# A change to a kernel

A Trainium2 kernel in Tile. Each change is traced through the code before it is run; then its result is given, and at the end why.

## The reference

~~~python
import jax, jax.numpy as jnp
from jax import lax
import numpy as np
D_MODEL = 2048
BATCH = 1
SEQ = 256
DEPTH = 2
HEAD_DIM = 128
ROPE_THETA = 10000.0
BLOCK_Q = 128
EPS = 1e-6
NEG_INF = -1e30
A_HEADS = 8
A_KV_HEADS = 2
IDX_HEADS = 16
IDX_DIM = 128
IDX_TOPK = 256
CONV_CH = 1024
CONV_WIDTH = 31
C_HEADS = 8
N_BRANCH = 3
A_WIDTH = A_HEADS * HEAD_DIM
A_KV_WIDTH = A_KV_HEADS * HEAD_DIM
C_WIDTH = C_HEADS * HEAD_DIM
SPLITS = (A_WIDTH, A_KV_WIDTH, A_KV_WIDTH, A_WIDTH,
          IDX_HEADS * IDX_DIM, IDX_DIM, IDX_HEADS,
          2 * CONV_CH, CONV_CH,
          C_WIDTH, C_WIDTH, C_WIDTH, C_WIDTH,
          N_BRANCH * D_MODEL)
IN_WIDTH = sum(SPLITS)
kernel_name = "hybrid_dsa_conformer_stickbreak_block"
def rms_norm(x, w):
    xf = x.astype(jnp.float32)
    y = xf * lax.rsqrt(jnp.mean(xf * xf, axis=-1, keepdims=True) + EPS)
    return (y * w.astype(jnp.float32)).astype(x.dtype)
def layer_norm(x, w, b):
    xf = x.astype(jnp.float32)
    mu = jnp.mean(xf, axis=-1, keepdims=True)
    var = jnp.mean(jnp.square(xf - mu), axis=-1, keepdims=True)
    y = (xf - mu) * lax.rsqrt(var + EPS)
    return (y * w.astype(jnp.float32) + b.astype(jnp.float32)).astype(x.dtype)
def rope_tables(seq, dim):
    inv = 1.0 / (ROPE_THETA ** (jnp.arange(0, dim, 2, dtype=jnp.float32) / dim))
    ang = jnp.arange(seq, dtype=jnp.float32)[:, None] * inv[None, :]
    return jnp.cos(ang), jnp.sin(ang)
def apply_rope(x, cos, sin):
    half = x.shape[-1] // 2
    xf = x.astype(jnp.float32)
    x1, x2 = xf[..., :half], xf[..., half:]
    c, s = cos[None, :, None, :], sin[None, :, None, :]
    return jnp.concatenate([x1 * c - x2 * s, x2 * c + x1 * s], axis=-1).astype(x.dtype)
def split_points():
    return [int(o) for o in np.cumsum(np.array(SPLITS))[:-1]]
def dsa_attention(q, k, v, qi, ki, wi, top_k):
    b, s, h, dh = q.shape
    g = h // A_KV_HEADS
    gather = jax.vmap(lambda arr, ids: arr[ids])
    outs = []
    for start in range(0, s, BLOCK_Q):
        end = start + BLOCK_Q
        tq = start + jnp.arange(BLOCK_Q)
        causal = jnp.arange(end)[None, :] <= tq[:, None]
        rel = jnp.einsum('bthd,bsd->bhts', qi[:, start:end].astype(jnp.float32), ki[:, :end].astype(jnp.float32))
        score = jnp.einsum('bhts,bth->bts', jax.nn.relu(rel), wi[:, start:end].astype(jnp.float32))
        score = jnp.where(causal[None], score, NEG_INF)
        kk = min(top_k, end)
        _, idx = lax.top_k(score, kk)
        valid = idx <= tq[None, :, None]
        ks = gather(k, idx)
        vs = gather(v, idx)
        qb = q[:, start:end].reshape(b, BLOCK_Q, A_KV_HEADS, g, dh)
        logits = jnp.einsum('btcgd,btncd->btcgn', qb.astype(jnp.float32), ks.astype(jnp.float32)) * (dh ** -0.5)
        logits = jnp.where(valid[:, :, None, None, :], logits, NEG_INF)
        p = jax.nn.softmax(logits, axis=-1)
        o = jnp.einsum('btcgn,btncd->btcgd', p.astype(v.dtype), vs)
        outs.append(o.reshape(b, BLOCK_Q, h * dh))
    return jnp.concatenate(outs, axis=1)
def stick_breaking_attention(q, k, v):
    b, s, h, dh = q.shape
    outs = []
    for start in range(0, s, BLOCK_Q):
        end = start + BLOCK_Q
        tq = start + jnp.arange(BLOCK_Q)
        strict = (jnp.arange(end)[None, :] < tq[:, None])[None, None]
        z = jnp.einsum('bthd,bshd->bhts', q[:, start:end].astype(jnp.float32), k[:, :end].astype(jnp.float32)) * (dh ** -0.5)
        log_beta = jax.nn.log_sigmoid(z)
        log_keep = jnp.where(strict, jax.nn.log_sigmoid(-z), 0.0)
        after = lax.cumsum(log_keep, axis=3, reverse=True) - log_keep
        a = jnp.where(strict, jnp.exp(log_beta + after), 0.0)
        o = jnp.einsum('bhts,bshd->bthd', a.astype(v.dtype), v[:, :end])
        outs.append(o.reshape(b, BLOCK_Q, h * dh))
    return jnp.concatenate(outs, axis=1)
def conformer_conv(u, conv_w, conv_b, ln_w, ln_b):
    a, gt = jnp.split(u, 2, axis=-1)
    y = a * jax.nn.sigmoid(gt)
    y = lax.conv_general_dilated(y, conv_w.astype(y.dtype), window_strides=(1,),
                                 padding=[(CONV_WIDTH - 1, 0)],
                                 dimension_numbers=('NWC', 'WIO', 'NWC'),
                                 feature_group_count=CONV_CH) + conv_b
    y = layer_norm(y, ln_w, ln_b)
    return jax.nn.silu(y)
def hybrid_layer(x, norm_w, w_in, conv_w, conv_b, cln_w, cln_b, w_a_out, w_b_out, w_c_out, w_out, cos, sin, top_k):
    b, s, _ = x.shape
    h = rms_norm(x, norm_w)
    proj = h @ w_in
    (qa, ka, va, za, qi, ki, wi, ub, zb, qc, kc, vc, zc, gates) = jnp.split(proj, split_points(), axis=-1)
    qa = apply_rope(qa.reshape(b, s, A_HEADS, HEAD_DIM), cos, sin)
    ka = apply_rope(ka.reshape(b, s, A_KV_HEADS, HEAD_DIM), cos, sin)
    va = va.reshape(b, s, A_KV_HEADS, HEAD_DIM)
    qi = apply_rope(qi.reshape(b, s, IDX_HEADS, IDX_DIM), cos, sin)
    ki = apply_rope(ki.reshape(b, s, 1, IDX_DIM), cos, sin)[:, :, 0]
    wi = wi * (IDX_HEADS ** -0.5) * (IDX_DIM ** -0.5)
    y_a = (dsa_attention(qa, ka, va, qi, ki, wi, top_k) * jax.nn.silu(za)) @ w_a_out
    y_b = (conformer_conv(ub, conv_w, conv_b, cln_w, cln_b) * jax.nn.silu(zb)) @ w_b_out
    qc = qc.reshape(b, s, C_HEADS, HEAD_DIM)
    kc = kc.reshape(b, s, C_HEADS, HEAD_DIM)
    vc = vc.reshape(b, s, C_HEADS, HEAD_DIM)
    y_c = (stick_breaking_attention(qc, kc, vc) * jax.nn.silu(zc)) @ w_c_out
    g = jax.nn.sigmoid(gates).reshape(b, s, N_BRANCH, D_MODEL)
    merged = g[:, :, 0] * y_a + g[:, :, 1] * y_b + g[:, :, 2] * y_c
    return x + merged @ w_out
def setup_inputs(seed: int = 0) -> dict:
    key = jax.random.key(seed)
    ks = jax.random.split(key, 14)
    f32 = jnp.float32
    nrm = lambda k, shape, scale: jax.random.normal(k, shape, f32) * scale
    return {
        "x": nrm(ks[0], (BATCH, SEQ, D_MODEL), 1.0),
        "norm_w": 1.0 + nrm(ks[1], (DEPTH, D_MODEL), 0.02),
        "w_in": nrm(ks[2], (DEPTH, D_MODEL, IN_WIDTH), D_MODEL ** -0.5),
        "conv_w": nrm(ks[3], (DEPTH, CONV_WIDTH, 1, CONV_CH), CONV_WIDTH ** -0.5),
        "conv_b": nrm(ks[4], (DEPTH, CONV_CH), 0.01),
        "conv_ln_w": 1.0 + nrm(ks[5], (DEPTH, CONV_CH), 0.02),
        "conv_ln_b": nrm(ks[6], (DEPTH, CONV_CH), 0.01),
        "w_a_out": nrm(ks[7], (DEPTH, A_WIDTH, D_MODEL), A_WIDTH ** -0.5),
        "w_b_out": nrm(ks[8], (DEPTH, CONV_CH, D_MODEL), CONV_CH ** -0.5),
        "w_c_out": nrm(ks[9], (DEPTH, C_WIDTH, D_MODEL), C_WIDTH ** -0.5),
        "w_out": nrm(ks[10], (DEPTH, D_MODEL, D_MODEL), (2.0 * D_MODEL) ** -0.5),
        "final_norm_w": 1.0 + nrm(ks[11], (D_MODEL,), 0.02),
    }
def reference(x, norm_w, w_in, conv_w, conv_b, conv_ln_w, conv_ln_b, w_a_out, w_b_out, w_c_out, w_out, final_norm_w):
    seq = x.shape[1]
    top_k = min(IDX_TOPK, seq // 4)
    cos, sin = rope_tables(seq, HEAD_DIM)
    for i in range(DEPTH):
        x = hybrid_layer(x, norm_w[i], w_in[i], conv_w[i], conv_b[i], conv_ln_w[i], conv_ln_b[i],
                         w_a_out[i], w_b_out[i], w_c_out[i], w_out[i], cos, sin, top_k)
    return rms_norm(x, final_norm_w)
_drawn_inputs = setup_inputs
def setup_inputs(seed=0):
    import zlib
    import numpy as np
    out = dict(_drawn_inputs(seed))
    spreads = {}
    factors = {'norm_w': 4.499, 'conv_b': 8.0, 'conv_ln_w': 8.0, 'conv_ln_b': 8.0, 'final_norm_w': 2.91}
    for name, (base, spread) in spreads.items():
        noise = np.random.default_rng([zlib.crc32(name.encode()), seed]).standard_normal(out[name].shape)
        drawn = base * np.exp(spread * noise) if base else spread * noise
        out[name] = __import__('jax').numpy.asarray(drawn.astype(out[name].dtype))
    for name, factor in factors.items():
        out[name] = (out[name] * factor).astype(out[name].dtype)
    return out
~~~

## The kernel

This version passes the check below. Parts that the changes do not touch are left out, as marked.

~~~python
from contextlib import ExitStack, contextmanager, nullcontext
from functools import partial
import concourse.bass as bass
import concourse.tile as tile
from concourse import mybir
from concourse._compat import with_exitstack
F32 = mybir.dt.float32
F32R = mybir.dt.float32r
AF = mybir.ActivationFunctionType
ALU = mybir.AluOpType
AX = mybir.AxisListType
P = 128
S = 256
NT = S // P
D = 2048
KD = D // P
CW = 1024
KC = CW // P
# ... lines 19 to 21 left out
TOPK = 64
TAPS = 31
PRE = 2
LATER = 10
# ... lines 26 to 41 left out
def trunk(ctx: ExitStack, tc: tile.TileContext, x, w_in, xt, w_a, w_b, w_c, w_out,
# ... lines 43 to 45 left out
    wp = ctx.enter_context(tc.tile_pool(name="weights", bufs=1))
# ... lines 47 to 49 left out
    ap = ctx.enter_context(tc.tile_pool(name="acc", bufs=2, space=bass.MemoryType.PSUM))
    mp = ctx.enter_context(tc.tile_pool(name="mm", bufs=2, space=bass.MemoryType.PSUM))
# ... lines 52 to 74 left out
    def slot(dt=F32):
        return sp.tile([P, KC, S], dt, tag="s8", bufs=13, name=nm("s8"))
# ... lines 77 to 82 left out
    def parts(n):
        return [slot(F32R).rearrange("p (k w) t -> p k w t", w=2) for _ in range(n // 4)]
    class Lazy(list):
        def __init__(self, n, make):
            super().__init__([None] * n)
            self.make = make
        def __getitem__(self, i):
            if super().__getitem__(i) is None:
                self[i] = self.make()
            return super().__getitem__(i)
    def part(b, i, k, n=1, ts=slice(0, S)):
        return b[k // 4][:, k % 4:k % 4 + n, i, ts]
# ... lines 95 to 98 left out
    def split_at(b, k, n, src, ts=slice(0, S)):
        split(hi(b, k, n, ts), lo(b, k, n, ts), src)
    def mm_tile():
        return mp.tile([P, 1024], F32, tag="mm", name=nm("mm"))
    def acc_tile():
        return ap.tile([P, 2, 512], F32, tag="acc", name=nm("acc"))
    def t4():
        return tp.tile([P, 1024], F32, tag="t4", bufs=4, name=nm("t4"))
    def ev():
        return tp.tile([P, 512], F32, tag="ev", bufs=3, name=nm("ev"))
    def small(w=16, bufs=8):
        return tp.tile([P, w], F32, tag=f"sm{w}", bufs=bufs, name=nm("sm"))
# ... lines 111 to 153 left out
    def drain(after):
# ... lines 155 to 170 left out
    def load_unit(w, k0, kn, segs, dst=None):
        n = sum(c for _, c in segs)
        raw = wp.tile([P, kn, n], F32, tag="raw", bufs=4, name=nm("raw"))
        if dst is None:
            dst = (wp.tile([P, kn, n], F32R, tag=t, bufs=3, name=nm(t)) for t in ("wh", "wl"))
# ... lines 176 to 205 left out
    def mult(o, lhsT, rhs, start, stop):
        newest[0] = nc.tensor.matmul(o, lhsT, rhs, start=start, stop=stop, skip_group_check=True)
        return newest[0]
    def chunk_T(w, c0, n, act, nk):
        acc = acc_tile()
        nf = n // P
        ku = min(8, 1024 // n)
        for k0 in range(0, nk, ku):
            wh, wl = unit(w, k0, ku, [(c0, n)])
            for k in range(ku):
                both = act[(k0 + k) // 4][:, (k0 + k) % 4]
                for f in range(nf):
                    mult(acc[:, f, :].rearrange("p (w t) -> p w t", w=2), wh[:, k, f * P:(f + 1) * P],
                         both, k0 + k == 0, False)
            for k in range(ku):
                for f in range(nf):
                    mm = mult(acc[:, f, :S], wl[:, k, f * P:(f + 1) * P], hi(act, k0 + k)[:, 0, :],
                              False, k0 + k == nk - 1)
            background(mm)
        return acc[:, :nf, :]
    def away(srcs, tmp, offset=None):
# ... lines 227 to 230 left out
        with tc.high_priority(offset=offset):
            for t, src in enumerate(srcs):
# ... lines 233 to 240 left out
    def turned(srcs, use, later=LATER, tmp=None, offset=None, least=None):
        n = len(srcs)
        if tmp is None:
            tmp = tp.tile([P, n * 512], F32, tag="zt", bufs=1, name=nm("zt"))
        c = srcs[0].shape[1]
        z = away([v.rearrange("p (k e) -> p k e", e=P) for v in srcs], tmp[:, :n * c], offset)
        def rest():
            y = tp.tile([P, n * 512], F32, tag="zy", bufs=1, name=nm("zy"))
            y = y[:, :n * c].rearrange("p (u k i) -> p u k i", u=n * 4, i=32)
            back(z, y)
            yield later - 2 if least is None else max(least, c0 + later - count[0])
            yield from use(y)
        c0 = count[0]
        pending.append([c0 + 2, rest()])
# ... lines 255 to 258 left out
    def chunk_F(w, c0, act, nk, use, later=LATER):
        turned(chunk_N(w, [(c0, 512)], act, nk), use, later)
    def total(acc, dst):
        with tc.high_priority():
            nt = acc.shape[2] // 2
            nc.scalar.copy(dst, acc[:, :, nt:])
            nc.vector.tensor_add(dst, acc[:, :, :nt], dst)
    def summed(acc):
        nf = acc.shape[1]
        v = ev()[:, :nf * acc.shape[2] // 2]
        v3 = v.rearrange("p (f t) -> p f t", f=nf)
        total(acc, v3)
        return v, v3
    def chunk_first(act, units, accs=None, ks=(0, KD)):
        acc = accs or token_accs()
        for k0 in range(*ks, 2):
            ks, between, *at = units(k0)
            order = [(n, u) for n in range(3) for u in ks]
            if between:
                order = [(n, u) for u in ks for n in range(2)] + [(2, u) for u in ks]
            for m, (n, (k, w_)) in enumerate(order):
# ... lines 280 to 282 left out
                for t in range(NT):
                    mm = mult(acc[t], part(act, i, k, 1, slice(t * P, (t + 1) * P))[:, 0, :], w_[j],
                              k == 0 and n == 0, k == KD - 1 and n == 2)
            background(mm)
        return acc
    opened = []
    def opens(acc):
        if any(acc is v for v in opened):
            return False
        opened.append(acc)
        return True
    def token_products(accs, n, w_, act, k0, ku, nk, ts, banks=False):
        for i, j in ((0, 0), (1, 0), (0, 1)):
            for t, acc in zip(ts, accs):
                for k in range(ku):
                    a = part(act, i, k0 + k, 1, slice(t * P, (t + 1) * P))[:, 0, :]
                    mm = mult(acc[:, :n], a, w_[j][:, k, :], opens(acc) if banks else k0 + k == 0 and i == 0 and j == 0,
                              k0 + k == nk - 1 and j == 1)
        return mm
    def token_accs():
        acc = acc_tile()
        return [acc[:, t, :] for t in range(NT)]
    def chunk_N(w, segs, act, nk, ku=2, accs=None, ks=None, banks=False):
        n = sum(c for _, c in segs)
        if accs is None:
            accs = token_accs()
        for k0 in range(*(ks or (0, nk)), ku):
            background(token_products(accs, n, unit(w, k0, ku, segs), act, k0, ku, nk, range(NT), banks))
        return accs
    class Unit:
        size, before, early, more, now, after = 1, (), (), (), (), ()
        def __init__(self, load, products):
            self.load, self.products = load, products
    def plain(w, c0, act, k0, accs, nk, banks=False, ts=range(NT)):
        def products(u):
            return token_products(accs(), 512, u[1:], act, k0, 2, nk, ts, banks)
        def load():
            u = load_unit(w, k0, 2, [(c0, 512)])
            count[0] -= 1
            return u
        return Unit(load, products)
    def halves(tiles):
        return [v[:, i * 512:(i + 1) * 512] for v in tiles for i in range(2)]
    def quarters(v):
        v = v.rearrange("p (k a) t -> p k (a t)", a=2)
        return [v[:, i, :] for i in range(4)]
    def forms(v):
# ... lines 330 to 341 stand in the diff
            return w[k * P:(k + 2) * P, c0 + n * 512:c0 + (n + 1) * 512].rearrange("(k p) c -> p k c", p=P)
        def fetch(b):
            v = slot().rearrange("p (k a) t -> p k (a t)", a=2)
            with tc.high_priority():
                for h in range(2):
                    held[b, h] = v[:, h * 2:h * 2 + 2, :]
                    nc.sync.dma_start(held[b, h], block(b, h))
        def add(h, to, b):
            nc.vector.tensor_add(held[to, h], held[to, h], held[b, h])
        def sub(h, b, a, k0, t, bank):
            ts = slice(t * P, (t + 1) * P)
            def load():
                if (b, h) not in held:
                    k, n = (int(i) - 1 for i in b)
                    u = load_unit(w, k * 4 + h * 2, 2, [(c0 + n * 512, 512)])
                    count[0] -= 1
                    held[b, h] = u[0]
                    return u
                return (held[b, h], *(wp.tile([P, 2, 512], F32R, tag=v, bufs=3, name=nm(v)) for v in ("wh", "wl")))
# ... lines 361 to 368 stand in the diff
            return u
        def grow(h, to, b):
# ... lines 371 to 398 stand in the diff
        def ahead(n):
            if n + 4 < len(units):
                for f in units[n + 4].before:
                    f()
                got[n + 4] = units[n + 4].load()
            with tc.high_priority():
                if 0 <= n + 3 < len(units):
                    for f in units[n + 3].early:
                        f()
            if 0 <= n + 2 < len(units):
                high(got[n + 2])
                low(got[n + 2])
                with tc.high_priority():
                    for f in units[n + 2].more:
                        f()
        for n in range(-4, 0):
            ahead(n)
        for n, u in enumerate(units):
            ahead(n)
            count[0] += u.size
            run_tails(count[0])
            mm = u.products(got.pop(n))
            with tc.high_priority():
                for f in u.now:
                    f()
                for f in u.after:
                    tasks.insert(0, f)
                if u.size == 1 and tasks:
                    tasks.pop(0)()
            background(mm)
        with tc.high_priority():
            for f in tasks:
                f()
    def rsqrt_mean(ssum, n, buf=None):
        w_ = ssum.shape[-1]
        if buf is None:
            buf = small(8)[:, :4 * w_]
        m, r, a, b = (buf[:, i * w_:(i + 1) * w_] for i in range(4))
        with tc.high_priority(offset=URGENT):
            nc.scalar.activation(r, ssum, AF.Sqrt, scale=1.0 / n, bias=eps)
            nc.vector.tensor_scalar(m, ssum, 1.0 / n, EPS, op0=ALU.mult, op1=ALU.add)
            nc.vector.reciprocal(r, r)
            nc.vector.tensor_mul(a, r, r)
            nc.vector.scalar_tensor_tensor(b, m, -0.5, a, op0=ALU.mult, op1=ALU.mult)
            nc.vector.scalar_tensor_tensor(r, b, 1.5, r, op0=ALU.add, op1=ALU.mult)
        return r
    def warm_sqrt():
        d = small(1)
        tc.keep_in_program_order(nc.scalar.activation(d, eps, AF.Sqrt))
    def diag_cols(r):
        h, l = pair(S)
        with tc.high_priority(offset=URGENT):
            for t in range(NT):
                ts, rt = slice(t * P, (t + 1) * P), r[:, t:t + 1]
                nc.vector.tensor_scalar(h[:, ts], ident, rt, None, op0=ALU.mult)
                nc.vector.scalar_tensor_tensor(l[:, ts], ident, rt, h[:, ts].bitcast(F32), op0=ALU.mult, op1=ALU.subtract)
        return h, l
    def split(h, l, src):
        nc.scalar.copy(h, src)
# ... lines 458 to 460 left out
    def rope_F(dst, y):
        k = y.shape[2]
        s = t4()[:, :k * S].rearrange("p (u k i) -> p u k i", k=k, i=32)
        nc.scalar.copy(s[0:64], y[64:128])
        nc.scalar.copy(s[64:128], y[0:64])
        yield 1
# ... lines 467 to 470 left out
        nc.vector.tensor_add(blocks(dst), by_feature(y), by_feature(s))
    def rope(acc, *dsts):
        a, a3 = summed(acc)
        nh, nt = a3.shape[1:]
        sw = ev()[:, :nh * nt]
        with tc.high_priority():
            nc.scalar.copy(sw[0:64, :], a[64:128, :])
            nc.scalar.copy(sw[64:128, :], a[0:64, :])
# ... lines 479 to 482 left out
            for dst in dsts:
                two = isinstance(dst, tuple)
                e = o + (dst[0] if two else dst).shape[2]
                if two:
                    nc.vector.tensor_add(a3[:, :, o:e], a3[:, :, o:e], s3[:, :, o:e])
                    split(*dst, a3[:, :, o:e])
                else:
                    nc.vector.tensor_add(dst, a3[:, :, o:e], s3[:, :, o:e])
                o = e
    def sigmoid_of(y):
        sg = t4().rearrange("p (u k i) -> p u k i", k=4, i=32)
        nc.scalar.activation(sg, y, AF.Sigmoid)
        return sg
    def gate(c0, o, b, w, hx, done=None):
        def use(k, y):
            sg = sigmoid_of(y)
            yield 1
            while done is not None and done.count(k // 4) < NT:
                advance(stages[0])
            nc.vector.tensor_mul(y, y, sg)
            nc.vector.tensor_mul(y, y, blocks(o[:, k:k + 4, :]).rearrange("p k u i -> p u k i"))
            split(blocks(hi(b, k, 4)), blocks(lo(b, k, 4)), by_feature(y))
        for k in range(0, KC, 4):
            chunk_F(w, c0 + k * P, hx, KD, partial(use, k), LATER + 2 if k else LATER - 1)
    def tap(yT, cv, pr, c, q):
        wq = pr[:, P_CW + c * TAPS + q:P_CW + c * TAPS + q + 1]
        o = cv[:, c, :]
        if q == 0:
            nc.vector.tensor_scalar(o, yT[:, c, 0:S], wq, pr[:, P_CB + c:P_CB + c + 1], op0=ALU.mult, op1=ALU.add)
        else:
            nc.vector.scalar_tensor_tensor(o, yT[:, c, q:q + S], wq, o, op0=ALU.mult, op1=ALU.add)
    def x_squares(xc, ssq, q, ts, offset=URGENT):
        n = xc[0].shape[-1]
        sq = ev()
        with tc.high_priority(offset=offset):
            for xt, t in zip(xc, ts):
                nc.scalar.activation(sq[:, :n], xt, AF.Square, accum_out=ssq[:, t, q:q + 1])
    def x_parts_F(xn, k, nw, y):
        xT, ux = xn
        xs = xT[k // KC][:, k % KC:k % KC + 4, :]
# ... lines 523 to 544 left out
    ssq = None
    for layer in range(DEPTH):
# ... lines 547 to 551 left out
        hx = parts(KD)
# ... lines 553 to 555 left out
        with tc.manual_schedule(engines={nc.vector.engine}), ExitStack() as order:
# ... lines 557 to 611 left out
            def next_unit(k0):
                _, wh, wl = ready.pop(0)
# ... lines 614 to 699 left out
            def early(k0):
# ... lines 701 to 738 left out
        def taps(j, yT=yT, cv=cv, pr=pr):
# ... lines 740 to 744 left out
            while ops:
                n = 1 + (len(waiting) % 3 > 0)
                waiting.append([4, ops[:n]])
# ... lines 748 to 812 left out
        for h in range(0, NIH, 4):
            if h == NIH - 4:
                key_index_values()
            acc = acc_tile()
            low_ = mm_tile().rearrange("p (f t) -> p f t", f=4)[:, :, :S - TOPK]
            for k0 in range(0, KD, 2):
# ... lines 819 to 825 left out
                for k in range(2):
                    kk = k0 + k
                    for f in range(4):
                        mm = mult(low_[:, f, :], wl[:, k, f * P:(f + 1) * P], hi(hx, kk)[:, 0, TOPK:],
# ... lines 830 to 912 left out
        def attend(t, cs, qaT=qaT, roped=roped, kaT=kaT, qk=qk, va=va, bias=bias, attended=attended):
# ... lines 914 to 916 left out
            while True:
# ... lines 918 to 920 left out
                yield min(wait, 6)
# ... lines 922 to 942 left out
            mx, sm = small(nh), small(nh)
# ... lines 944 to 984 left out
        for j in range(2):
            a = chunk_N(w, [(O_VC + j * 512, 512)], hx, KD)
            for t in range(NT):
                with tc.high_priority():
                    nc.scalar.copy(vcr[:, t, j * 512:(j + 1) * 512], a[t])
# ... lines 990 to 995 left out
        def stick(h0, stuck=stuck, qcT=qcT, kcT=kcT, vcr=vcr, diag=diag):
# ... lines 997 to 1002 left out
            yield 2
            pss = [mm_tile() for _ in range(2)]
            for h in range(4):
                for n, (i, j) in enumerate(((0, 0), (0, 1), (1, 0))):
# ... lines 1007 to 1012 left out
            for ps in pss:
                nk, lb = t4(), t4()
# ... lines 1015 to 1021 left out
                nc.vector.scalar_tensor_tensor(nk[:, :768], ps[:, :768], 0.0, nk[:, :768],
                                               op0=ALU.max, op1=ALU.add)
                for d in diag(nk):
                    nc.vector.tensor_mul(d, d, smask2)
                pairs.append((nk, lb))
            pr_ = pair(768)
            split(*pr_, pairs[0][0][:, :768])
            yield 11
            for nk, lb in pairs:
                if nk is not pairs[0][0]:
                    pr_ = pair(768)
                    split(*pr_, nk[:, :768])
                    yield 4
                pc = mm_tile()
                for i, v in enumerate(pr_):
                    nc.tensor.matmul(pc[:, :512], upper_r, v[:, :512], start=i == 0, stop=False)
                for i, v in enumerate(pr_):
                    nc.tensor.matmul(pc[:, :512].rearrange("p (h t) -> p h t", h=2)[:, :, P:S], ones_r,
                                     v[:, 512:768].rearrange("p (h t) -> p h t", h=2), start=False, stop=i == 1)
                for i, v in enumerate(pr_):
# ... lines 1042 to 1046 left out
            yield 2
# ... lines 1048 to 1050 left out
            with behind():
                split(*vp, vcr[:, 0, h0 * P:(h0 + 4) * P])
                for g, (_, lb) in enumerate(pairs):
                    split(*(v[:, g * 512:(g + 1) * 512] for v in wp_), lb[:, :512])
            yield 3
            po = mm_tile()
            for q in range(4):
                for n, (i, j) in enumerate(((0, 0), (0, 1), (1, 0))):
# ... lines 1059 to 1065 left out
            nc.scalar.copy(qcT[:, h0:h0 + 4, :], po.rearrange("p (h t) -> p h t", h=4))
            stuck.extend([h0 // 4] * NT)
            yield 1
        def sticks(stick=stick):
            for h0 in range(0, NH, 4):
                yield from stick(h0)
        start(sticks())
        def mean_parts(v):
            h, l = pair(S)
            nc.scalar.activation(h, v, AF.Copy, scale=1.0 / CW)
            nc.vector.scalar_tensor_tensor(l, v, 1.0 / CW, h.bitcast(F32), op0=ALU.mult, op1=ALU.subtract)
            return h, l
        def summed_parts(ps, vs):
            for i, v in enumerate(vs):
                nc.tensor.matmul(ps, ones_r, v, start=i == 0, stop=i == 1)
        def conv_norm(cv=cv, pr=pr):
            work = t4()
            red = [work[:, i * S:(i + 1) * S] for i in range(4)]
            sums = red[2:]
            for i in range(2):
                nc.vector.tensor_reduce(red[i], cv[:, i * 4:i * 4 + 4, :].rearrange("p c t -> p t c"), op=ALU.add, axis=AX.X)
            nc.vector.tensor_add(red[0], red[0], red[1])
            vs = mean_parts(red[0])
            yield 3
            ps = mm_tile()
            summed_parts(ps[:, :S], vs)
            for i in range(2):
                cs = cv[:, i * 4:i * 4 + 4, :]
                nc.vector.tensor_sub(cs, cs, heads(ps[:, :S], 4))
                sq = t4()
                nc.scalar.activation(sq.rearrange("p (c t) -> p c t", c=4), cs, AF.Square)
                nc.vector.tensor_reduce(sums[i], sq.rearrange("p (c t) -> p t c", c=4), op=ALU.add, axis=AX.X)
            nc.vector.tensor_add(sums[0], sums[0], sums[1])
            vs = mean_parts(sums[0])
            yield 6
            ps = mm_tile()
            summed_parts(ps[:, :S], vs)
            r = rsqrt_mean(ps[:, :S], 1, t4())
            for i in range(2):
                cs = cv[:, i * 4:i * 4 + 4, :]
                nc.vector.tensor_mul(cs, cs, heads(r, 4))
                sg = t4()
                for c in range(4):
                    cc = i * 4 + c
                    lw, lb = pr[:, P_LW + cc:P_LW + cc + 1], pr[:, P_LB + cc:P_LB + cc + 1]
                    nc.scalar.activation(sg[:, c * S:(c + 1) * S], cs[:, c, :], AF.Sigmoid, bias=lb, scale=lw)
                    nc.vector.tensor_scalar(cs[:, c, :], cs[:, c, :], lw, lb, op0=ALU.mult, op1=ALU.add)
                nc.vector.tensor_mul(cs, cs, sg.rearrange("p (c t) -> p c t", c=4))
# ... lines 1114 to 1126 stand in the diff
            if b == 0:
                nc.vector.tensor_mul(dst, y[t], sg[t])
            else:
                nc.vector.tensor_mul(sg[t], y[t], sg[t])
                nc.vector.tensor_add(dst, dst, sg[t])
        for b in (0, 2):
            gx = ga if b == 0 else gc
            for j in range(4):
                if b == 0 and j == 3:
                    gc = parts(KC)
                    gate(O_ZC, qcT, gc, w, hx, stuck)
                if b == 2 and j == 2:
                    flush()
                    start(conv_norm())
                if b == 2 and j == 3:
                    finish()
                    gb = parts(KC)
                    gate(O_ZB, cv, gb, w, hx)
# ... lines 1145 to 1151 stand in the diff
                sg = [ev() for _ in range(NT)]
                with tc.high_priority():
                    for t in range(NT):
                        nc.scalar.activation(sg[t], g[t], AF.Sigmoid)
                if j == 0:
                    settle()
                y = chunk_N((w_a, w_c)[b // 2][layer], [(j * 512, 512)], gx, KC)
# ... lines 1159 to 1219 stand in the diff
            xc = t4()[:, :NT * n].rearrange("p (t d) -> p t d", t=NT)
            with tc.high_priority():
                if layer == 0:
                    nc.sync.dma_start(xc, xin[:, :, c0:c0 + n])
                else:
                    nc.sync.dma_start(xc, x1[:, :, c0:c0 + n].rearrange("t p d -> p t d"))
            return xc
        def emit_x(xc, accs, q, c0, ts):
            n = xc.shape[-1]
            with tc.high_priority(offset=URGENT):
                for a_, t in zip(accs, ts):
                    nc.vector.tensor_add(xc[:, t, :], a_, xc[:, t, :])
            sq = ev()
# ... lines 1233 to 1247 stand in the diff
        def arrive(q):
# ... lines 1249 to 1269 stand in the diff
            us = stretch(q, *ks)
            us[0].before = [partial(ask, q)]
# ... lines 1272 to 1288 stand in the diff
        with tc.high_priority(offset=URGENT):
            nc.vector.reduce_sum(known, ssq[:, :, :3], axis=AX.X)
            nc.vector.tensor_scalar(half, known, -0.5 / D, -0.5 * EPS, op0=ALU.mult, op1=ALU.add)
            nc.vector.tensor_scalar(known, known, 1.0 / D, EPS, op0=ALU.mult, op1=ALU.add)
        c0, n = 1536, 512
        xc = residual(c0, n)
        accs = acc[3]
        oh, ol = ([slot(F32R).rearrange("p (k a) t -> p k (a t)", a=2) for _ in range(2)] for _ in range(2))
        for k0 in range(0, KC, 2):
            ks = slice(k0 % 4, k0 % 4 + 2)
            unit(w_out[layer], KC + k0, 2, [(c0, n)], dst=(oh[k0 // 4][:, ks, :], ol[k0 // 4][:, ks, :]))
        for t in range(NT):
            m, r, b = (small(1) for _ in range(3))
            kn, hf, ss = known[:, t:t + 1], half[:, t:t + 1], ssq[:, t, 3:4]
            if t < NT - 1:
                for h in range(2):
                    token_products([accs[t]], n, (oh[h], ol[h]), mx, KC + h * 4, 4, KD, [t])
                emit_x(xc, [accs[t]], 3, c0, [t])
            else:
                token_products([accs[t]], n, (oh[0], ol[0]), mx, KC, 4, KD, [t])
                token_products([accs[t]], n, (oh[1], ol[1]), mx, KC + 4, 2, KD - 2, [t])
                with tc.high_priority(offset=URGENT):
                    nc.vector.tensor_add(xc[:, t, :], accs[t], xc[:, t, :])
                sa, kn, hf = (small(1) for _ in range(3))
                sq = ev()
                for j, (pt, s_) in enumerate(((mm_tile(), sa), (mm_tile(), ss))):
                    js = slice(j * 256, (j + 1) * 256)
                    for q, (i, v) in enumerate(((0, oh), (1, oh), (0, ol))):
                        for k in range(2):
                            mult(pt[:, :256], part(mx, i, KD - 2 + k, 1, slice(t * P, (t + 1) * P))[:, 0, :],
                                 v[1][:, 2 + k, js], q == 0 and k == 0, q == 2 and k == 1)
                    with tc.high_priority(offset=URGENT):
# ... lines 1321 to 1331 stand in the diff
                nc.vector.reciprocal(r, r)
                nc.vector.tensor_scalar(b, r, r, m, op0=ALU.mult, op1=ALU.mult)
                nc.vector.scalar_tensor_tensor(r, b, 1.5, r, op0=ALU.add, op1=ALU.mult)
                for j0, j1, eng in ((0, 256, nc.sync), (1536, D, nc.scalar), (256, 896, nc.sync), (896, 1536, nc.sync)):
                    js = slice(j0, j1)
                    if eng is nc.scalar:
                        nc.scalar.mul(xfr[t][:, js], xfr[t][:, js], r)
                    else:
                        nc.vector.tensor_scalar(xfr[t][:, js], xfr[t][:, js], r, None, op0=ALU.mult)
                    eng.dma_start(out[t * P:(t + 1) * P, js], xfr[t][:, js])
def _constants(nw, params):
    import numpy as np
    c = np.zeros((P, C_END), np.float32)
    c[:, C_NW:C_ID] = nw.reshape(P, -1)
    c[:, C_PR:] = params.reshape(P, -1)
    i = np.arange(P)
    c[:, C_ID:C_ID + P] = np.eye(P, dtype=np.float32)
    c[:, C_CB + P:C_CB + S] = np.where(i[None, :] <= i[:, None], 0.0, NEG)
    c[:, C_SM:C_SM + P] = i[:, None] < i[None, :]
# ... lines 1351 to 1358 left out
def kernel(x, norm_w, w_in, conv_w, conv_b, conv_ln_w, conv_ln_b, w_a_out, w_b_out, w_c_out, w_out,
# ... lines 1360 to 1362 left out
    from concourse.bass_utils import run_bass_kernel_spmd as _run
    def col(a, k):
        return np.asarray(a).reshape(DEPTH, k, P).transpose(2, 0, 1)
    cw = np.asarray(conv_w).reshape(DEPTH, TAPS, KC, P).transpose(3, 0, 2, 1).reshape(P, DEPTH, KC * TAPS)
    params = np.concatenate([cw, col(conv_b, KC), col(conv_ln_w, KC), col(conv_ln_b, KC)],
                            axis=2)
    ins = {
        "x": np.asarray(x).reshape(S, D), "w_in": w_in,
        "xt": np.concatenate([col(norm_w, KD).reshape(P, -1),
                              np.asarray(x).reshape(S, KD, P).transpose(2, 1, 0).reshape(P, -1)], axis=1), "w_a": w_a_out, "w_b": w_b_out, "w_c": w_c_out,
        "w_out": w_out, "fnw": final_norm_w, "consts": _constants(col(norm_w, KD), params),
# ... lines 1374 to 1376 left out
    for name, a in ins.items():
        a = np.ascontiguousarray(a)
        arrays[f"in_{name}_dram"] = a
        args.append(nc.dram_tensor(f"in_{name}_dram", a.shape, mybir.dt.from_np(a.dtype), kind="ExternalInput").ap())
    args.append(nc.dram_tensor("out_0_dram", (S, D), F32, kind="ExternalOutput").ap())
# ... lines 1382 to 1384 left out
    return r.results[0]["out_0_dram"].reshape(1, S, D)
~~~

## The check

Each version is built for the chip and then run in the instruction-level simulator with its race detector on. The run must end, and the outputs must be finite and agree with the reference within bounds. A version can fail by a data race, a semaphore race, a deadlock, NaN or inf, wrong values, a read of memory that it has not written, or a refusal by the build. The simulator fills memory that was never written with NaN and refuses most reads of bytes that still belong to an earlier tile. Tile gives a tile its slot at its first write; tiles of one tag take their slots in the order in which the code first writes them, while other ready work may be reordered; a deadlock over slots is found when the kernel is built.

## Change 1, to the kernel above

~~~diff
--- before.py
+++ after.py
@@ -330,12 +330,16 @@
         (a11, a12), (a21, a22) = ([v[:, i * 4:i * 4 + 4, t * P:(t + 1) * P] for i in range(2)] for t in range(NT))
         nc.vector.tensor_sub(a22, a21, a22)
         nc.vector.tensor_sub(a21, a21, a11)
+        yield 1
         nc.vector.tensor_sub(a11, a11, a22)
         nc.vector.tensor_sub(a12, a12, a11)
     def seven(w, c0, act, sums, banks, keep, by_units):
-        X, Y, Z, W = banks
+        X, W, Z, Y = range(4)
         held = {}
-        V, U2, U1, R5 = keep
+        V, U2, U1, R5 = range(4)
+        def combine(op, dst, a, b):
+            dst, a, b = ({"b": banks, "k": keep}[n][0][i] for n, i in (dst, a, b))
+            op(dst, a, b)
         def block(b, h):
             k, n = (int(i) - 1 for i in b)
             k = k * 4 + h * 2
@@ -361,8 +365,8 @@
             def products(u):
                 for i, j in ((0, 0), (1, 0), (0, 1)):
                     for k in range(2):
-                        mm = mult(bank, part(a, i, k0 + h * 2 + k, 1, ts)[:, 0, :], u[1 + j][:, k, :],
-                                  opens(bank), False)
+                        mm = mult(banks[0][bank], part(a, i, k0 + h * 2 + k, 1, ts)[:, 0, :], u[1 + j][:, k, :],
+                                  opens(banks[0][bank]), False)
                 return mm
             u = Unit(load, products)
             u.size = 0.5
@@ -371,28 +375,28 @@
             nc.gpsimd.dma_start(held[to, h], block(b, h), accum_op=ALU.add)
         p1, p2, p4 = (("11", act, 0, 0, X), ("21", act, 4, 0, X), ("11", act, 4, 1, W))
         p5, p6, p3 = (("11", sums, 4, 1, Z), ("11", sums, 0, 0, Y), ("22", sums, 4, 0, Z))
-        p7 = ("12" if by_units else "22", sums, 0, 1, Y)
-        order = [p1, p7, p5, p6, p3, p2, p4] if by_units else [p1, p2, p5, p3, p6, p7, p4]
+        p7 = ("12", sums, 0, 1, Y)
+        order = [p1, p7, p5, p6, p3, p2, p4] if by_units else [p1, p2, p5, p6, p3, p7, p4]
         subs = [sub(h, *v) for v in order for h in range(2)]
         P1, P2, P3, P4, P5, P6, P7 = (subs[order.index(p) * 2:][:2] for p in (p1, p2, p3, p4, p5, p6, p7))
         for h in range(2):
-            if by_units:
-                P7[h].early = [partial(add, h, "11", "12"), partial(add, h, "12", "22")]
-                P6[h].early = [partial(add, h, "11", "22")]
-            else:
+            if not by_units:
                 P1[h].more = [partial(grow, h, "11", "12")]
-                P3[h].early = [partial(add, h, "11", "22")]
-                P3[h].more = [partial(grow, h, "22", "12")]
+            P7[h].early = [partial(add, h, "11", "12")] * by_units + [partial(add, h, "12", "22")]
+            P6[h].early = [partial(add, h, "11", "22")]
             P6[h].more = [partial(grow, h, "11", "21")]
-        P1[1].now = [lambda: nc.scalar.copy(V, X)]
-        P5[1].now = [lambda: nc.vector.tensor_sub(R5, Z, V)]
+        add_, sub_ = nc.vector.tensor_add, nc.vector.tensor_sub
+        P1[1].now = [lambda: nc.scalar.copy(keep[0][V], banks[0][X])]
+        P5[1].now = [partial(combine, sub_, ("k", R5), ("b", Z), ("k", V))]
+        last_y = P6 if by_units else P7
         if by_units:
-            P7[1].now = [lambda: nc.vector.tensor_add(U1, V, Y)]
-            P6[1].now = [lambda: nc.vector.tensor_sub(U1, Y, U1), lambda: nc.vector.tensor_sub(U2, V, Y)]
+            P7[1].now = [partial(combine, add_, ("k", U1), ("k", V), ("b", Y))]
+            P6[1].now = [partial(combine, sub_, ("k", U1), ("b", Y), ("k", U1))]
         else:
-            P6[1].now = [lambda: nc.vector.tensor_sub(U1, Y, V)]
-            P7[1].now = [lambda: nc.vector.tensor_sub(U2, V, Y)]
-        return fetch, subs, {(0, 1): U2, (1, 0): U1, (1, 1): R5}
+            P6[1].now = [partial(combine, sub_, ("k", U1), ("b", Y), ("k", V))]
+        last_y[1].now = [*last_y[1].now, partial(combine, sub_, ("k", U2), ("k", V), ("b", Y))]
+        extra = {(0, 1): U2, (1, 0): U1, (1, 1): R5}
+        return fetch, subs, lambda q, t: keep[0][extra[q, t]] if (q, t) in extra else None
     def run(units, tasks):
         tasks = list(tasks)
         got = {}
@@ -1114,13 +1118,17 @@
         mg = [v.rearrange("p a b -> p (a b)").rearrange("p (j t d) -> p j t d", j=2, t=NT) for v in big()]
         mx = Lazy(KD // 4, lambda: parts(4)[0])
         mf = Lazy(1, long_slot)
+        sums = Lazy(KC // 4, lambda: parts(4)[0])
         def use_m(j, y):
             split(blocks(hi(mx, j * 4, 4)), blocks(lo(mx, j * 4, 4)), by_feature(y))
             if j < 2:
                 nc.scalar.copy(blocks(mf[0][:, j * 4:j * 4 + 4, :]), by_feature(y))
             if j == 1:
                 yield 1
-                forms(mf[0])
+                yield from forms(mf[0])
+                for i in (4, 0):
+                    yield 1
+                    split_at(sums, i, 4, mf[0][:, i:i + 4, :])
             yield 0
         def merge(b, j, t, y, sg):
             dst = mg[j // 2][:, j % 2, t, :]
@@ -1145,7 +1153,7 @@
                     hs, v = parts(KC), long_slot()
                     for i in (0, 4):
                         nc.vector.tensor_add(v[:, i:i + 4, :], hi(hx, i, 4).bitcast(F32), lo(hx, i, 4).bitcast(F32))
-                    forms(v)
+                    list(forms(v))
                     for i in (4, 0):
                         split_at(hs, i, 4, v[:, i:i + 4, :])
                 g = chunk_N(w, [(O_G + b * D + j * 512, 512)], hx, KD)
@@ -1159,61 +1167,46 @@
                 with tc.high_priority():
                     for t in range(NT):
                         merge(b, j, t, y, sg)
-        X, W, Z, Y = halves([mm_tile(), mm_tile()])
+        def banks():
+            return Lazy(1, lambda: halves([mm_tile(), mm_tile()]))
         og = O_G + D
-        keep = halves([t4(), t4()])
-        fetch, subs, extra = seven(w, og + 1024, hx, hs, (X, Y, Z, W), keep, True)
+        g_banks, kept = banks(), Lazy(1, lambda: halves([t4(), t4()]))
+        fetch, subs, share = seven(w, og + 1024, hx, hs, g_banks, kept, True)
         units = []
-        tasks = []
         for j in range(4):
             if j < 2:
                 g, sg = Lazy(1, token_accs), Lazy(NT, ev)
             else:
-                g, sg = [((X, W), (Z, Y))[j - 2]], keep[j * 2 - 4:j * 2 - 2]
-            y = Lazy(1, token_accs)
+                g = Lazy(1, lambda j=j: g_banks[0][j * 2 - 4:j * 2 - 2])
+                sg = Lazy(1, lambda j=j: kept[0][j * 2 - 4:j * 2 - 2])
             def gates(j, g, sg):
                 for t in range(NT):
-                    v = g[0][t]
-                    if (j - 2, t) in extra:
-                        nc.vector.tensor_add(sg[t], v, extra[j - 2, t])
-                        v = sg[t]
-                    nc.scalar.activation(sg[t], v, AF.Sigmoid)
+                    v, to = g[0][t], sg[t] if j < 2 else sg[0][t]
+                    if share(j - 2, t) is not None:
+                        nc.vector.tensor_add(to, v, share(j - 2, t))
+                        v = to
+                    nc.scalar.activation(to, v, AF.Sigmoid)
                 if j == 0:
                     settle()
-            def turn(j):
-                turned([mg[j // 2][:, j % 2, t, :] for t in range(NT)], partial(use_m, j), LATER - 1 - (j == 3))
             def close(j, t, y, sg):
-                merge(1, j, t, y[0], sg)
+                merge(1, j, t, y[0], sg if j < 2 else sg[0])
                 if t == NT - 1:
-                    turn(j)
+                    turned([mg[j // 2][:, j % 2, t, :] for t in range(NT)], partial(use_m, j), LATER - 1 - (j == 3))
+            y = Lazy(1, token_accs)
             gs = [plain(w, og + j * 512, hx, k, partial(g.__getitem__, 0), KD, j > 1) for k in range(8 * (j > 1), KD, 2)]
             ys = [plain(w_b[layer], j * 512, gb, k, partial(y.__getitem__, 0), KC) for k in range(0, KC, 2)]
             gs[-1].now = [partial(gates, j, g, sg)]
-            close = [partial(close, j, t, y, sg) for t in range(NT)]
-            if j < 3:
-                ys[-1].after = close[::-1]
-            else:
-                tasks = close
-            units.append((gs, ys))
-        (g0, y0), (g1, y1), (g2, y2), (g3, y3) = units
-        units = g0 + y0 + g1 + y1 + g2 + y2 + g3 + y3
-        for n, b in ((0, "11"), (1, "22")):
-            units[n].before = [partial(fetch, b)]
-        for n, u in enumerate(subs):
-            units.insert(2 + n + 24 * n // 13, u)
-        with tc.manual_schedule(engines={nc.vector.engine}):
-            run(units, [])
+            ys[-1].after = [partial(close, j, t, y, sg) for t in reversed(range(NT))]
+            units += gs + ys
+        ys[-1].now = [warm_sqrt]
+        units[0].before, units[1].before = [partial(fetch, "11")], [partial(fetch, "22")]
+        woven = [(1.5 + 22 * n / 13, u) for n, u in enumerate(subs)]
         last = layer == DEPTH - 1
-        warm_sqrt()
+        ssq = small(8).rearrange("p (t j) -> p t j", t=NT)
         if last:
-            ssq = small(8).rearrange("p (t j) -> p t j", t=NT)
-            xf = [slot(), slot()]
-            xfr = [v.rearrange("p a b -> p (a b)") for v in xf]
-            fw = slot()
-            fwr = fw.rearrange("p a b -> p (a b)")
-            nc.sync.dma_start(fwr, fnw.partition_broadcast(P))
+            xfr = Lazy(NT, lambda: slot().rearrange("p a b -> p (a b)"))
+            fw = Lazy(1, lambda: slot().rearrange("p a b -> p (a b)"))
         else:
-            ssq = small(8).rearrange("p (t j) -> p t j", t=NT)
             xn = next_x()
         nwn = cst[:, C_NW + (DEPTH - 1) * KD:C_NW + DEPTH * KD]
         def residual(c0, n):
@@ -1233,15 +1226,18 @@
             for t in ts:
                 with tc.high_priority(offset=URGENT):
                     nc.scalar.activation(sq[:, :n], xc[:, t, :], AF.Square, accum_out=ssq[:, t, q:q + 1])
-                nc.vector.tensor_mul(xfr[t][:, c0:c0 + n], xc[:, t, :], fwr[:, c0:c0 + n])
+                nc.vector.tensor_mul(xfr[t][:, c0:c0 + n], xc[:, t, :], fw[0][:, c0:c0 + n])
         wo = w_out[layer]
         p0 = 0 if last else 2
-        X, W, Z, Y = [v[:, i * 512:(i + 1) * 512] for v in (mm_tile(), mm_tile()) for i in range(2)]
-        acc = {p0: [X, W], p0 + 1: [Z, Y]}
-        xcs = {}
+        o_banks = banks()
+        fetch, subs, part_of = seven(wo, p0 * 512, mx, sums, o_banks, Lazy(1, lambda: quarters(slot())), False)
+        acc, xcs = {}, {}
         def accs(q):
             if q not in acc:
-                acc[q] = [acc_tile().rearrange("p t c -> p (t c)")[:, :512] for _ in range(NT)] if q == 3 else token_accs()
+                if q - p0 in (0, 1):
+                    acc[q] = o_banks[0][(q - p0) * 2:(q - p0) * 2 + 2]
+                else:
+                    acc[q] = [acc_tile().rearrange("p t c -> p (t c)")[:, :512] for _ in range(NT)] if q == 3 else token_accs()
             return acc[q]
         def ask(q):
             xcs[q] = residual(q * 512, 512)
@@ -1249,21 +1245,18 @@
             xc = xcs[q]
             for t in range(NT):
                 nc.vector.tensor_add(xc[:, t, :], acc[q][t], xc[:, t, :])
-                if (q - p0, t) in extra:
-                    nc.vector.tensor_add(xc[:, t, :], xc[:, t, :], extra[q - p0, t])
+                if part_of(q - p0, t) is not None:
+                    nc.vector.tensor_add(xc[:, t, :], xc[:, t, :], part_of(q - p0, t))
         def leave(q):
             xc, c0 = xcs[q], q * 512
             x_squares([xc[:, t, :] for t in range(NT)], ssq, q, range(NT))
             if last:
                 for t in range(NT):
-                    nc.vector.tensor_mul(xfr[t][:, c0:c0 + 512], xc[:, t, :], fwr[:, c0:c0 + 512])
+                    nc.vector.tensor_mul(xfr[t][:, c0:c0 + 512], xc[:, t, :], fw[0][:, c0:c0 + 512])
             else:
                 turned([xc[:, t, :] for t in range(NT)], partial(x_parts_F, xn, c0 // P, nwn), LATER - 2 - (q == 3),
                        t4() if q == 1 else None, least=3)
                 nc.scalar.dma_start(x1[:, :, c0:c0 + 512].rearrange("t p d -> p t d"), xc)
-        sums = parts(KC)
-        fetch, subs, extra = seven(wo, p0 * 512, mx, sums, (X, Y, Z, W), quarters(slot()), False)
-        tasks += [partial(split_at, sums, i, 4, mf[0][:, i:i + 4, :]) for i in (4, 0)]
         def stretch(q, *ks):
             return [plain(wo, q * 512, mx, k, partial(accs, q), KD, q in (p0, p0 + 1)) for k in ks]
         def closing(q, *ks):
@@ -1272,17 +1265,18 @@
             us[-1].after = [partial(leave, q), partial(arrive, q)]
             return us
         if last:
-            units = (stretch(2, *range(0, 12, 2)) + stretch(0, 8, 10) + closing(2, 12, 14) + stretch(3, 0, 2, 4, 6)
-                     + closing(0, 12, 14) + closing(1, 8, 10, 12, 14))
+            units += (stretch(2, *range(0, 12, 2)) + stretch(0, 8, 10) + closing(2, 12, 14)
+                      + stretch(3, 0, 2, 4, 6) + closing(0, 12, 14) + closing(1, 8, 10, 12, 14))
+            units[46].before = [lambda: nc.sync.dma_start(fw[0], fnw.partition_broadcast(P))]
         else:
-            units = (stretch(0, *range(0, 12, 2)) + stretch(1, *range(0, 12, 2)) + closing(0, 12, 14)
-                     + closing(1, 12, 14) + closing(2, 8, 10, 12, 14) + closing(3, 8, 10, 12, 14))
-        for n, b in ((0, "11"), (3, "22")):
+            units += (stretch(0, *range(0, 12, 2)) + stretch(1, *range(0, 12, 2)) + closing(0, 12, 14)
+                      + closing(1, 12, 14) + closing(2, 8, 10, 12, 14) + closing(3, 8, 10, 12, 14))
+        for n, b in ((34, "11"), (41, "22")):
             units[n].before = [*units[n].before, partial(fetch, b)]
-        for n, u in enumerate(subs):
-            units.insert(2 + 2 * n, u)
+        woven += [(36.5 + 17 * n / 13, u) for n, u in enumerate(subs)]
+        woven = sorted([*enumerate(units), *woven], key=lambda e: e[0])
         with tc.manual_schedule(engines={nc.vector.engine}):
-            run(units, tasks)
+            run([u for _, u in woven], [])
         if not last:
             continue
         known, half = small(2), small(2)
@@ -1321,11 +1315,11 @@
                         nc.vector.tensor_add(xc[:, t, js], pt[:, :256], xc[:, t, js])
                         nc.scalar.activation(sq[:, js], xc[:, t, js], AF.Square, accum_out=s_)
                         if j == 0:
-                            nc.vector.tensor_mul(xfr[t][:, c0:c0 + 256], xc[:, t, js], fwr[:, c0:c0 + 256])
+                            nc.vector.tensor_mul(xfr[t][:, c0:c0 + 256], xc[:, t, js], fw[0][:, c0:c0 + 256])
                 with tc.high_priority(offset=URGENT):
                     nc.vector.tensor_scalar(kn, sa, 1.0 / D, known[:, t:t + 1], op0=ALU.mult, op1=ALU.add)
                     nc.vector.tensor_scalar(hf, sa, -0.5 / D, half[:, t:t + 1], op0=ALU.mult, op1=ALU.add)
-                    nc.vector.tensor_mul(xfr[t][:, c0 + 256:D], xc[:, t, js], fwr[:, c0 + 256:D])
+                    nc.vector.tensor_mul(xfr[t][:, c0 + 256:D], xc[:, t, js], fw[0][:, c0 + 256:D])
             with tc.high_priority(offset=URGENT):
                 nc.scalar.activation(r, ss, AF.Sqrt, scale=1.0 / D, bias=kn)
                 nc.vector.tensor_scalar(m, ss, -0.5 / D, hf, op0=ALU.mult, op1=ALU.add)
~~~

### Trace

1. The hunks in order.
- `forms` becomes a generator with one `yield 1` between its four in-place subtractions.
- `seven` takes lazy `banks` and `keep`; X, W, Z, Y are indices 0 to 3. Its second form now uses block "12" for p7 and the order p1, p2, p5, p6, p3, p7, p4. It returns a lookup function instead of a dict.
- `use_m(1)` now runs `forms` over several units and writes `sums` (two s8 slots).
- The caller for `hs` wraps it in `list(...)`.
- The gate units and the output units join in one `run`. The mm banks, the kept t4 tiles, `xfr` and `fw` become lazy, `warm_sqrt` moves into a `now`, and the fetches sit at base units 34, 41 (and 46 for `fw`).
- `fwr` becomes `fw[0]` throughout.

2. Names and laziness. `Lazy.__getitem__(0)` calls `make` once and stores the list. `g_banks[0][j * 2 - 4:j * 2 - 2]` slices a plain list, so j=2 gives X, W and j=3 gives Z, Y, the same objects that `banks[0][bank]` returns. Does `opens`, which compares with `is`, still see one object? The list keeps it, so each bank gets `start=True` once. In `combine`, the tuple `(dst, a, b)` of the generator is evaluated before the names are rebound. `share` and `part_of` are separate names, and each closure keeps its own `keep`. The first `fetch` is bound in partials before it is rebound.

3. Algebra of the second form. P1 uses b11. `P1[h].more` makes "11" = b11+b12, used by P5. `P6[h].early` makes it b11+b12+b22, used by P6. `P6[h].more` adds b21, used by P4. P3 uses plain b22. P7 loads "12" itself, then `add "12","22"` gives b12+b22; before the change it was b22+b12. `[...] * by_units` with False is an empty list. Y receives P6, U1 = Y-V, then P7, U2 = V-Y. Z receives P5, R5 = Z-V, then P3. These are the earlier values. In the first form, U1 = V+P7, then Y-U1 = P6-V, then U2 = V-Y, also unchanged.

4. Timing of in-place weight changes. `early` acts at n+3, `high`/`low` at n+2. Could `P6[0].early` alter "11" before P5[0] is split? The subs lie 22/13 or 17/13 base units apart, so a whole unit separates neighbours and P6[0] is at least 4 positions after P5[0]; the split comes first. "12" is loaded at n+4 and its `early` comes at n+3, one step later. It holds a `raw` slot until its `low`, as a plain unit does.

5. Positions. Base units: j=0 is 0–11, j=1 is 12–23, j=2 is 24–31, j=3 is 32–39, and output units start at 40. Gate subs sit at 1.5 through 23.5, before the j=2 gate products at 24, so X holds only P1 when V is copied. Output subs sit at 36.5 through 53.5.

6. Is `mx` written before the output units read it? j=0 turns long before. For j=1, the closes pop at units 23 and 24, so `use_m(1)` runs about 9 counts later, near 33. P1 at 36.5 reads `mx[0]`, and P2 at 39.1 reads `mx[1]`. The splits into `sums` come after yields: first part of `forms` at 34, the rest at 35, `sums[1]` at 36, `sums[0]` at 37. P5[0] reads `sums[1]` at 41.7 and P6[0] reads `sums[0]` at 44.35. The margin is about five units.

7. Later parts. j=2 turns at 32 and writes `mx[2]` near 41; k=8 is first read at unit 44. j=3 turns at 40 with 8 counts; six half-size subs bring that to about 46, and k=12 is first read at 48 in the last layer and at 52 in the other. Each reader follows its writer in program order.

8. PSUM. mm has 2 tiles of two banks. The gate tiles end at `gates` of j=2 (unit 27) and j=3 (unit 35). The output tiles are first written at 36.5 (X) and 41.7 (Z). acc: j=3's y is read by the closes at 39 and 40, while unit 40 takes the other slot. In the last layer `accs(3)` needs both acc tiles at unit 50; `arrive(2)` pops at 49. No wait turns back on itself. Each accumulator half is a full 2 KiB bank, and the Trainium skill's PSUM page says `first_mm` clears only the written bank and quadrants, so starting W at unit 46 does not disturb X.

9. Does plain work contaminate Z, Y or X before the saves? In the last layer q=0 starts at 46, after V; q=1 starts at 56, after P7 at 50.9. In the other layer q=2 and q=3 come after 52. U2 is ready before `arrive` of its column.

10. s8 slots, 13. Is there a cycle when the output fetch comes early? Fetch "11" is issued at unit 30. Taking `big` and `long_slot` as s8, live are hx 4, gb 2, mg 1, mx 1, mf 1, plus the fetch: 10. By 33, `mx[1]` makes 11. hx ends with unit 35, before `sums` take two at 36 and 37. Then the kept slot and fetch "22" are added with four slots back. Late in the last layer: mx 4, sums 2, kept 1, fetch 2, xfr 2, fw 1 make 12. The definitions of `big`, `long_slot` and `next_x` are left out; `next_x` is called earlier, but slots go by first write.

11. t4, 4 slots: the two kept tiles end at the j=2 close at unit 32 and at the j=3 close at unit 40. The first `ask` is about unit 45. zt and zy: j=1's zy is last read at 33 and j=2's is written at 37; j=2's is read at 41 and j=3's is written at 42. They pass in order.

12. Fetch order: P1[0] of the output loads at its position minus 4, three positions after the fetch for base 34, so `held` contains it. Fetch "22" at base 41 precedes `P6[0].early`. `fw[0]` is requested before unit 46 and read at `leave(2)` after 49. Each `before` is rebuilt with `[*..., ...]`, so nothing is dropped.

13. Operands: `combine` reads one PSUM tensor and one SBUF tensor on VectorE, as the PSUM page of the Trainium skill requires. gpsimd DMA touches only SBUF and DRAM. `warm_sqrt` now stands inside a high-priority block; it writes its own small tile. How `keep_in_program_order` combines with priority is not shown.

14. Forecast. The riskiest new access is P5's read of `sums[1]` at 41.7, closed by `split_at(sums, i, 4, ...)` in `use_m` at about 36. Slot pressure around units 33 to 41 comes next and stays within 13. No fault was found; what remains is the hidden helpers.

Verdict before the run: it passes the check (chance of passing: 84 in 100).

### Result

The version passed the check.

## Why change 1 passed

A near version gave wrong values:

~~~text
output 0 (1, 256, 2048): relative error 8.683e-02 (under 2e-2 is asked for); farthest at (0, 188, 167): -2.355347156524658 for -5.912336826324463
~~~

From that version to this one:

~~~diff
--- before.py
+++ after.py
@@ -1266,6 +1266,6 @@
             return us
         if last:
-            units += (stretch(2, *range(0, 12, 2)) + stretch(0, 8, 10) + stretch(1, 8) + closing(2, 12, 14)
-                      + stretch(3, 0, 2, 4, 6) + closing(0, 12, 14) + closing(1, 10, 12, 14))
+            units += (stretch(2, *range(0, 12, 2)) + stretch(0, 8, 10) + closing(2, 12, 14)
+                      + stretch(3, 0, 2, 4, 6) + closing(0, 12, 14) + closing(1, 8, 10, 12, 14))
             units[46].before = [lambda: nc.sync.dma_start(fw[0], fnw.partition_broadcast(P))]
         else:
~~~

The easiest place to break is bank Y, which serves two purposes. In the last layer `accs` hands column block 1 the banks Z and Y, so every `closing(1, ...)` unit adds plain products for tokens 128–255 into Y. Before that, Y must hold only P6 and P7, because `last_y[1].now` takes U2 = V − Y there, and `extra` sends U2 to (0, 1): block 0, tokens 128–255.

With `36.5 + 17 * n / 13`, P7's halves stand at 49.58 and 50.88. In the passing order the last layer's q=1 starts at base unit 56, after the save.

The near version put `stretch(1, 8)` at base 48, between P6's save at 45.65 and P7's at 50.88. U2 then lost the k=8 product of block 1. The message's farthest point, token 188 and column 167, lies in exactly that half of that block. Z was already safe, since R5 is taken at 43.04. Block 1 itself still sums to the right total.

The deciding rule comes from the code: a save from a shared accumulator must come before any product meant only for the final total. The instructions are properly ordered among themselves, so the run reports values, not a race. That U2 alone is wrong is inferred; no run isolates it.

On a chip. No chip run of this version is shown, and a pass in the simulator leaves that open.

The trace in hindsight. The forecast was right. Step 9 decided it: "q=1 starts at 56, after P7 at 50.9" is exactly the order that the near version broke.

One count in step 7 is false: "six half-size subs bring that to about 46". From the turn at unit 40 up to unit 46 there are five, at 40.42, 41.73, 43.04, 44.35 and 45.65. With six whole units they give 8.5, more than the 8 counts. Weighed the same way, j=2's 9 counts from unit 32 are reached at unit 40 (8 whole units and three half-size subs give 9.5), but `background` steps only `pending[0]`, and `use_m(1)` stays there until unit 37, so the write of `mx[2]` and the zy read in step 11 fall at 42, not 41; the order is unchanged.

Step 12 is also wrong that "Each `before` is rebuilt with `[*..., ...]`": only base units 34 and 41 are, while units 0, 1 and 46 are assigned plainly. Nothing is dropped, because those three had an empty `before`.

Step 10 rested on guesses about `big` and `long_slot`, step 7 on the hidden scheduling of `pending` in `background`, and step 13 left the priority question open. The pass settles that these cause no build deadlock or wrong value in the simulator.

To carry over. When units that share a PSUM accumulator are reordered, list each accumulator's mid-stream saves and check that no product meant only for the final total is issued into that bank before the last save.
